# A change to a kernel

A Trainium2 kernel in raw Bass. Each change is traced through the code before it is run; then its result is given, and at the end why.

## The inputs

From the reference program:

~~~python
D_MODEL = 1024
BATCH = 1
SEQ = 128
DEPTH = 2
DEC_BATCH = 1
DEC_SEQ = 256
PAST_LEN = 128
GRID_W = 64
BRANCH_W = 512
N_BRANCH = 4
H_A = 4
DH_A = 128
MLSTM_CHUNK = 128
H_B = 8
DH_B = 64
NA_ROWS = 8
NA_COLS = 16
NA_QCB = 16
NA_KSPAN = 32
H_C = 8
KV_C = 2
DH_C = 64
SWA_WINDOW = 128
SWA_BLK = 128
H_D = 4
DH_D = 64
QBLK = 128
N_GROUPS = 4
EXP_PER_GROUP = 4
N_EXPERTS = N_GROUPS * EXP_PER_GROUP
TOP_K_INNER = 2
D_EXPERT = 256
ROPE_BASE = 10000.0
EPS = 1e-6
IN_SPLITS = (H_A * DH_A, H_A * DH_A, H_A * DH_A, H_A * DH_A, 2 * H_A, 2 * H_A,
             H_B * DH_B, H_B * DH_B, H_B * DH_B,
             H_C * DH_C, KV_C * DH_C, KV_C * DH_C,
             H_D * 2 * DH_D, H_D * 2 * DH_D, H_D * 2 * DH_D,
             N_BRANCH * D_MODEL)
N_IN = sum(IN_SPLITS)
kernel_name = 'hybrid_diffusion_trunk_step'
F32 = jnp.float32
~~~

The reference program's inputs, by name, type and shape:

~~~text
x_prompt: float32 [1, 128, 1024]
x_sample: float32 [1, 256, 1024]
cache_nat_k: float32 [1, 2, 128, 8, 64]
cache_nat_v: float32 [1, 2, 128, 8, 64]
cache_swa_k: float32 [1, 2, 128, 2, 64]
cache_swa_v: float32 [1, 2, 128, 2, 64]
cache_diff_k: float32 [1, 2, 128, 4, 128]
cache_diff_v: float32 [1, 2, 128, 4, 128]
state_mlstm_C: float32 [1, 2, 2, 4, 128, 128]
state_mlstm_n: float32 [1, 2, 2, 4, 128]
state_mlstm_m: float32 [1, 2, 2, 4]
c: float32 [1, 1024]
c_ctx: float32 [1024]
norm_mix: float32 [2, 1024]
norm_ffn: float32 [2, 1024]
norm_final: float32 [1024]
w_mod: float32 [2, 1024, 6144]
b_mod: float32 [2, 6144]
w_in: float32 [2, 1024, 10000]
mlstm_i_bias: float32 [2, 2, 4]
mlstm_f_bias: float32 [2, 2, 4]
mlstm_norm: float32 [2, 512]
nat_rpb: float32 [2, 8, 15, 31]
swa_sink: float32 [2, 8]
diff_lq1: float32 [2, 64]
diff_lk1: float32 [2, 64]
diff_lq2: float32 [2, 64]
diff_lk2: float32 [2, 64]
diff_subln: float32 [2, 128]
w_branch: float32 [2, 4, 512, 1024]
w_out: float32 [2, 1024, 1024]
router_group: float32 [2, 1024, 4]
router_expert: float32 [2, 1024, 16]
w_exp_gate: float32 [2, 16, 1024, 256]
w_exp_up: float32 [2, 16, 1024, 256]
w_exp_down: float32 [2, 16, 256, 1024]
~~~

## The kernel

This version passes the check below. Parts that the changes do not touch are left out, as marked.

~~~python
from contextlib import ExitStack
import numpy as np
import concourse.bass as bass
from concourse import mybir
F32 = mybir.dt.float32
F32R = mybir.dt.float32r
ALU = mybir.AluOpType
ACT = mybir.ActivationFunctionType
AX = mybir.AxisListType.X
P = 128
D = 1024
DEPTH = 2
T_LAT, T_CTX, PAST = 256, 128, 128
TILES = (T_LAT + T_CTX) // P
# ... lines 15 to 20 left out
KD = D // P
EPS = 1e-6
NEG = -1e30
CHUNKS = [("proj", s, 512, 4) for s in ("Aq", "Ak", "Av", "Ao", "Cq")]
# ... lines 25 to 30 left out
CHUNK_NO = {c[1] if c[0] == "proj" else c[:2]: i for i, c in enumerate(CHUNKS)}
GEMM = []
for _c, (_kind, _arg, _w, _nu) in enumerate(CHUNKS):
    GEMM += [(_c, _i, _nu) for _i in range(_nu)]
NG = len(GEMM)
FIRST_UNIT = {}
# ... lines 37 to 39 left out
LAST_UNIT = {c: FIRST_UNIT[c] + CHUNKS[c][3] - 1 for c in FIRST_UNIT}
GRP = 4
NT = GRP + (TILES * P - GRP) // P
OVER = NT - GRP
UNITS = [(_e, _u) for _e in (0, 1) for _u in range(4)] + [(0, 4), (0, 5)]
# ... lines 45 to 50 left out
UT = len(UNITS)
NMOD = 6 * KD
MQ = 4
# ... lines 54 to 57 left out
AU = [(ty, t, j) for ty in "BCD" for t in range(TILES) for j in range(4)]
ROPE = [("C", "q", 0), ("C", "q", 1), ("C", "k", 0), ("C", "k", 2), ("C", "k", 1),
        ("D", "q", 0), ("D", "q", 1), ("D", "k", 0), ("D", "k", 1)]
# ... lines 61 to 66 stand in the diff
        after[g] += steps
    put(0, ("dma", "stateC"))
# ... lines 69 to 100 left out
    for at, r in zip(ROPE_AFTER, ROPE):
# ... lines 102 to 125 left out
    for c in range(4):
        put(FIRST_UNIT[CHUNK_NO["branch", (3, 1)]], ("mt", c))
# ... lines 128 to 136 stand in the diff
    branch3 = steps.index(("gemm", FIRST_UNIT[CHUNK_NO["branch", (3, 0)]]))
    assert d_done < NG
# ... lines 139 to 145 stand in the diff
assert set(TP_NO) == set(TP)
STREAM = [s for s in SCHEDULE if s[0] in ("mod", "gemm")]
NU = len(STREAM) + GRP * UT
RAW = 6
# ... lines 150 to 158 stand in the diff
_o = 0
# ... lines 160 to 163 left out
class Signal:
    def __init__(self, handle, name, per_layer, unit=1, credit=0):
        self.handle, self.name, self.per_layer, self.unit, self.credit, self.n = handle, name, per_layer, unit, credit, 0
    def of(self, instruction):
        instruction.then_inc(self.handle, self.unit)
        self.n += 1
    def at(self, layer, index):
        return self.handle, self.value(layer, index)
# ... lines 172 to 178 stand in the diff
        def sb(name, shape, dt=F32):
            return ctx.enter_context(nc.sbuf_tensor(name, shape, dt))
        signals = {}
        def sg(name, unit=1, credit=0):
            h = ctx.enter_context(nc.semaphore(name))
            signals[name] = Signal(h, name, counts.get(name, 1000), unit, credit)
            return signals[name]
        raw = sb("raw", [P, RAW, 1024])
# ... lines 187 to 190 left out
        bhi0_at = (nc.sbuf_base + 31) // 32 * 32
# ... lines 192 to 200 left out
        qT = sb("qT", [P, 4, TILES * P])
        kT_at = (nc.sbuf_base + 31) // 32 * 32
        kT = sb("kT", [P, 4, TILES * P + PAST])
        ehi = nc.alloc_sbuf_tensor_at("ehi", [P, 2, TILES * P], F32R, offset=kT_at)
# ... lines 205 to 210 stand in the diff
        vc = sb("vc", [P, 512])
# ... lines 212 to 220 left out
        pcol = sb("pcol", [P, PCOLS])
        prow = sb("prow", [P, PROWS])
# ... lines 223 to 228 stand in the diff
        tri = sb("tri", [P, 2, P])
# ... lines 230 to 257 left out
        mrow = kdup[:, 0].rearrange("p a b n -> p (a b n)")
# ... lines 259 to 267 left out
        gact = sig[:, :, :].rearrange("p t n -> p (t n)")[:, TILES * DEXP:].rearrange("p (t n) -> p t n", t=TILES)
# ... lines 269 to 274 stand in the diff
        G = ctx.enter_context(nc.psum_tensor("G", [P, 3, 512], F32))
        S = ctx.enter_context(nc.psum_tensor("S", [P, 2, 512], F32))
        T = ctx.enter_context(nc.psum_tensor("T", [P, 2, 512], F32))
        O = ctx.enter_context(nc.psum_tensor("O", [P, 512], F32))
        w_in = [sg(f"w_in{i}", 16) for i in range(RAW)]
        w_more = [sg(f"w_more{i}", 16) for i in range(RING - RAW)]
# ... lines 281 to 284 left out
        ev_act = sg("ev_act")
# ... lines 286 to 291 stand in the diff
        hf_dve, hh_act, hl_dve = sg("hf_dve"), sg("hh_act"), sg("hl_dve")
# ... lines 293 to 299 stand in the diff
        mc_act, ct_dve, m_out = sg("mc_act"), sg("ct_dve"), sg("m_out", 16)
        ct_in = sg("ct_in", 16)
# ... lines 302 to 308 stand in the diff
        to_pe, th_act, tl_dve = sg("to_pe"), sg("th_act"), sg("tl_dve")
        lam_dve, lam_act = sg("lam_dve"), sg("lam_act")
        gt_pe, gr_act, g_out, g_in = sg("gt_pe"), sg("gr_act"), sg("g_out", 16), sg("g_in", 16)
        mt_pe, mh_act, ml_dve = sg("mt_pe"), sg("mh_act"), sg("ml_dve")
# ... lines 313 to 324 left out
        layer_end = sg("layer_end", credit=1)
# ... lines 326 to 338 left out
        def unit_done(g):
            c, i, n = GEMM[g]
            if i == n - 1:
                return tile_pe, TILES * c + TILES - 1
            return unit_pe, g - c
        def evacuated(c, t):
            if CHUNKS[c][0] in ("proj", "gate"):
                return ev_act, TILES * sum(CHUNKS[i][0] in ("proj", "gate") for i in range(c)) + t
            return ev_dve, TILES * sum(CHUNKS[i][0] not in ("proj", "gate") for i in range(c)) + t
# ... lines 348 to 358 left out
        def load_bias(act, l, b):
# ... lines 360 to 363 left out
            else:
                for m in range(2):
# ... lines 366 to 372 stand in the diff
            gl, el = rt[:, :, 0:4], rt[:, :, 4:20]
# ... lines 374 to 386 left out
            two, size, tiles, base, first, diff, slot = (rw[:, 1, 60:64], rw[:, 0, 60:64], rw[:, 0, 64:68], rw[:, 0, 68:72],
# ... lines 388 to 393 left out
            for t in range(TILES):
# ... lines 395 to 400 stand in the diff
                       gsel[:, t].unsqueeze(2).to_broadcast([P, 4, 4]), ALU.mult))
# ... lines 402 to 414 left out
            own(tt(sel2, sel2, b4(rw[:, :, 4:5]), ALU.mult))
# ... lines 416 to 421 stand in the diff
            own(V.tensor_scalar(tiles, tiles, 128.0, None, ALU.mult))
# ... lines 423 to 445 left out
        def _(sp):
            rows = a["tokens"]
            for dst, src in ((ident[:, :], a["ident"]), (tri[:, :, :], a["tri"]), (cmask[:, :, :], a["cmask"]),
# ... lines 449 to 454 stand in the diff
                gs = [None if s[0] == "mod" else s[1] for s in STREAM]
                def released(p):
# ... lines 457 to 463 stand in the diff
                    w_in[p % RAW].of(sp.dma_start(raw[:, p % RAW, :], a["units"][bass.ds(l * NU + p, 1), :, :]
# ... lines 465 to 467 left out
                for p in range(RAW):
                    released(p - RAW)
# ... lines 470 to 487 stand in the diff
                    elif s == ("experts",):
                        def expert_load(n, block):
                            r = n % RING
                            w = w_more[r] if r < RAW else w_in[r - RAW]
                            w.of(sp.dma_start(
                                expert_raw(n), a["units"][bass.ds(block + (l * NU + len(STREAM) + n % RAW), 1), :, :]
# ... lines 494 to 510 stand in the diff
                        def next_block(i, k, block):
                            for n in range(k * RAW, (k + 1) * RAW):
                                sp.wait_ge(*e_lo.in_tile(l, i, UT, n))
# ... lines 514 to 529 left out
            sp.wait_ge(layer_end.handle, DEPTH + 1)
            sp.dma_start(yacc[:, 0, :], a["norm_final"].partition_broadcast(P)).then_inc(fin_gain_in, 16)
            for t in range(TILES):
                sp.wait_ge(fin_y_dve, t + 1)
                sp.dma_start(out["tokens"][t], xn[:, t, :]).then_inc(fin_out, 16)
            sp.wait_ge(fin_out, 16 * TILES)
            for s, n in ((kv_out["B"], 2), (kv_out["C"], 2), (kv_out["D"], 2), (m_out, 6), (x_saved, 1), (g_out, 2)):
                sp.wait_ge(s.handle, 16 * n * DEPTH)
        @block.gpsimd
        def _(pool):
# ... lines 540 to 544 left out
            pool.memset(dummy[:, 0:1], 0.0).then_inc(lo_done.handle, RAW)
            pool.memset(dummy[:, 9:10], 0.0).then_inc(e_unit.handle, RAW)
            pool.memset(dummy[:, 10:11], 0.0).then_inc(e_lo.handle, RAW)
# ... lines 548 to 554 stand in the diff
                chain = [0]
                def need(s, i):
                    pool.wait_ge(s.handle, s.value(l, i))
                def own(ins):
                    pool_ord.of(ins)
                    chain[0] += 1
                    pool.wait_ge(*pool_ord.at(l, chain[0] - 1))
                def carry(c=0):
                    nc.gpsimd.tensor_tensor(dummy[:, c:c + 1], ones[:, 0:1], ones[:, 0:1], ALU.mult)
                def split(g):
                    pool.wait_ge(*hi_done.at(l, g))
                    k = g % CONV
                    lo_done.of(nc.gpsimd.tensor_tensor(wlo[:, k, :], raw[:, POS_OF[g] % RAW, :], whi[:, k, :].bitcast(F32),
                                                       ALU.subtract))
# ... lines 569 to 571 left out
                    return nc.gpsimd.tensor_tensor(dst, dst, cval[:, 0, 0:width], ALU.pow)
# ... lines 573 to 586 stand in the diff
# ... lines 587 to 643 left out
                    elif s == ("experts",):
# ... lines 645 to 647 left out
                        def rows_out(i):
# ... lines 649 to 651 left out
                            pool.wait_ge(y_out.handle, y_out.value(l, 0) + i * 16)
                            yo_free.of(nc.gpsimd.tensor_tensor(dummy[:, 12:13], ones[:, 0:1], ones[:, 0:1], ALU.mult))
                        def rows_in(i):
# ... lines 655 to 660 stand in the diff
# ... lines 661 to 676 left out
            nc.gpsimd.tensor_scalar(st[:, 0:3], st[:, 0:3], 1.0 / D, EPS, ALU.mult, ALU.add).then_inc(fin_rstd_pool, 1)
# ... lines 678 to 680 left out
        def _(act):
# ... lines 682 to 687 stand in the diff
                    act.wait_ge(s.handle, s.value(l, i))
                def own(ins):
                    act_ord.of(ins)
                    chain[0] += 1
                    act.wait_ge(*act_ord.at(l, chain[0] - 1))
                def split(g):
                    p = POS_OF[g]
                    w = w_in[p % RAW]
                    act.wait_ge(w.handle, w.value(l, p // RAW))
                    if g >= CONV:
                        need(*unit_done(g - CONV))
# ... lines 699 to 705 stand in the diff
                def rows_high(hf, i):
                    act.wait_ge(*q_t.in_tile(l, i, 2, hf))
# ... lines 708 to 714 left out
                def small_out(i, w):
                    act.wait_ge(*sp_pe.at(l, i))
                    sp_act.of(nc.scalar.activation(prob[0:w, 0, 0, :], O[0:w, 0:384], ACT.Copy))
                for s in SCHEDULE:
# ... lines 719 to 724 stand in the diff
                        for t in range(TILES):
                            if w == 1:
# ... lines 727 to 735 stand in the diff
                                                            .rearrange("p (t n) -> p t n", t=TILES), ACT.Copy))
# ... lines 737 to 745 left out
                    elif s[0] == "gemm":
# ... lines 747 to 751 left out
                        if i == n - 1 and kind in ("proj", "gate"):
                            for t in range(TILES):
# ... lines 754 to 764 left out
                                else:
# ... lines 766 to 768 left out
                                    if t == 0 and arg == "Bq":
                                        act.wait_ge(*rope_dve.at(l, 4))
# ... lines 771 to 811 left out
                    elif s == ("prepare",):
                        act.wait_ge(*par_in.at(l, 2))
                        smh_act.of(nc.scalar.activation(smhi[:, :, :], small[:, :, :], ACT.Copy))
                        act.wait_ge(*lam_dve.at(l, 0))
# ... lines 816 to 824 stand in the diff
# ... lines 825 to 829 left out
                    elif s[0] == "tp":
                        ty, w, j = s[1:]
                        i = TP_NO[ty, w, j]
                        act.wait_ge(*tp_pe.at(l, i))
# ... lines 834 to 890 left out
                    elif s[0] == "pv":
# ... lines 892 to 896 left out
                        else:
                            n = TYPES.index(ty)
                            if u == 12:
                                need(kv_out["B"], 1)
                                act.wait_ge(*rope_dve.at(l, 8))
# ... lines 902 to 904 left out
                    elif s == ("hn", 0):
                        act.wait_ge(*mh_dve.at(l, MU.index((1, 2))))
# ... lines 907 to 921 left out
                    elif s[0] == "mt":
                        c = s[1]
                        act.wait_ge(*mt_pe.at(l, c))
# ... lines 925 to 933 stand in the diff
                        rows_high(1, 0)
                    elif s == ("experts",):
                        def one_tile(i, last):
                            def tanh(e):
                                act.wait_ge(*e_unit.in_tile(l, i, UT, GATED[e]))
# ... lines 939 to 955 left out
                            act.wait_ge(*e_unit.in_tile(l, i, UT, UT - 1))
# ... lines 957 to 962 left out
            act.wait_ge(layer_end.handle, DEPTH + 1)
# ... lines 964 to 967 left out
        def _(pe):
            pe.wait_ge(const_in, 16 * NCONST)
# ... lines 970 to 975 stand in the diff
                    if i > passed.get(s.name, -1):
                        passed[s.name] = i
                        pe.wait_ge(s.handle, s.value(l, i))
                read = {b: None for b in ("S0", "S1", "T0", "T1", "O")}
                def free(*banks):
                    last = {}
                    for b in banks:
                        if read[b] is not None:
                            sgl, i = read[b]
                            last[sgl.name] = (sgl, max(i, last.get(sgl.name, (sgl, i))[1]))
                    for sgl, i in last.values():
                        need(sgl, i)
                def three(dst, st_hi, st_lo, mv_hi, mv_lo, start, stop):
# ... lines 989 to 998 stand in the diff
                        if j % MQ == 0:
                            free("O")
# ... lines 1001 to 1003 left out
                        for k in range(KD):
                            for q in range(MQ):
                                mm = nc.tensor.matmul(O[32 * q:32 * q + 32, c0:c0 + P], cond[:, k, :],
                                                      raw[:, MODPOS[j - MQ + 1 + q] % RAW, k * P:(k + 1) * P],
                                                      start=(k == 0), stop=(k == KD - 1))
# ... lines 1009 to 1022 stand in the diff
                            need(hf_dve, KD + c)
                            free(f"S{c % 2}")
                            for t in range(TILES):
                                mm = nc.tensor.transpose(S[:, c % 2, t * P:(t + 1) * P],
# ... lines 1027 to 1032 stand in the diff
                            free(f"T{c % 2}")
# ... lines 1034 to 1038 left out
                            if w and c:
# ... lines 1040 to 1045 stand in the diff
                        kind, arg, width, _ = CHUNKS[c]
# ... lines 1047 to 1071 left out
                    elif s == ("mgate",) or s == ("route",):
# ... lines 1073 to 1085 left out
                        if w == 16:
                            mg_pe.of(mm)
# ... lines 1088 to 1098 stand in the diff
                        for t in range(TILES):
# ... lines 1100 to 1251 left out
                    elif s[0] == "to":
# ... lines 1253 to 1255 left out
                        for t in range(TILES):
                            mm = nc.tensor.transpose(T[:, j % 2, t * P:(t + 1) * P],
                                                     slot["AD"[i] + "q"][:, t, j * P:(j + 1) * P], ident[:, :])
# ... lines 1259 to 1265 stand in the diff
                        read["T1"] = (gr_act, s[1])
# ... lines 1267 to 1276 left out
                    elif s == ("experts",):
                        def gate_up(i, e, u):
                            n = UNITS.index((e, u))
                            pe.wait_ge(*e_lo.in_tile(l, i, UT, n))
# ... lines 1281 to 1286 left out
                        def down(i, e, f):
                            n = UNITS.index((e, 4 + f))
                            pe.wait_ge(*e_lo.in_tile(l, i, UT, n))
# ... lines 1290 to 1303 left out
                        def turn(i):
                            pe.wait_ge(hs_in.handle, hs_in.value(l, 0) + (i - 1) * 16)
# ... lines 1306 to 1310 left out
                        def one_tile(i, last):
                            pe.wait_ge(*q_lo.in_tile(l, i, 2, 1))
                            for n, (e, u) in enumerate(UNITS):
# ... lines 1314 to 1323 left out
                                if n in TURN_HID:
# ... lines 1325 to 1331 stand in the diff
                        for hf in range(2):
                            for c in range(4):
                                for t in range(TILES):
                                    mm = nc.tensor.matmul((T[:, 1, :], G[:, 2, :])[hf][:, c * P:(c + 1) * P],
# ... lines 1336 to 1341 stand in the diff
                                                  start=(t == 0), stop=(t == TILES - 1))
# ... lines 1343 to 1347 left out
        def _(dve):
# ... lines 1349 to 1353 left out
            nc.vector.tensor_scalar(cond[:, :, :], cond_t, 0.5, None, ALU.mult).then_inc(cond_dve, 1)
            nc.vector.memset(dummy[:, 2:3], 0.0).then_inc(layer_end.handle, 1)
            nc.vector.memset(dummy[:, 4:5], 0.0).then_inc(e_hid.handle, 2)
# ... lines 1357 to 1362 stand in the diff
                    dve.wait_ge(s.handle, s.value(l, i))
                def own(*instructions):
                    for ins in instructions:
                        dve_ord.of(ins)
                        chain[0] += 1
                    dve.wait_ge(*dve_ord.at(l, chain[0] - 1))
                V = nc.vector
                def tt(o, i0, i1, op):
                    return V.tensor_tensor(o, i0, i1, op)
                def heads(ap):
# ... lines 1373 to 1378 stand in the diff
                def rows_low(hf, i):
                    dve.wait_ge(*q_hi.in_tile(l, i, 2, hf))
                    c4 = slice(4 * hf, 4 * hf + 4)
                    q_lo.of(tt(hlo[:, c4, 0:P], (T[:, 1, :], G[:, 2, :])[hf].rearrange("p (c n) -> p c n", c=4),
                               hhi[:, c4, 0:P].bitcast(F32), ALU.subtract))
                for s in SCHEDULE:
                    if s == ("prepare",):
# ... lines 1386 to 1392 left out
                        own(tt(lam[:, 5:6], lam[:, 4:5], row("lam", 0, 1), ALU.subtract))
# ... lines 1394 to 1413 stand in the diff
                        def low(c):
# ... lines 1415 to 1431 left out
                    elif s[0] == "gemm":
# ... lines 1433 to 1446 left out
                        if i == n - 1 and kind == "wout":
                            dve.wait_ge(*g_in.at(l, 1))
                            for t in range(TILES):
                                dve.wait_ge(*tile_pe.at(l, TILES * c + t))
                                if arg == 0:
                                    dve.wait_ge(*x_in.at(l, 0))
                                    dve.wait_ge(*ev_pool.at(l, pooled(CHUNK_NO["branch", (3, 1)], t)))
# ... lines 1454 to 1651 left out
# ... lines 1652 to 1658 stand in the diff
# ... lines 1659 to 1727 left out
def _stream(i):
    units = np.empty((DEPTH, NU, P, 1024), np.float32)
    o = {}
    at = 0
# ... lines 1732 to 1769 left out
def _layout(i):
# ... lines 1771 to 1774 left out
    pcol = np.concatenate([cols(i["norm_mix"]), cols(i["norm_ffn"]), cols(i["b_mod"]),
# ... lines 1776 to 1797 left out
    cond = np.zeros((P, KD, 32), np.float32)
# ... lines 1799 to 1831 left out
~~~

## The check

Each version is built for the chip and then run in the instruction-level simulator with its race detector on. The run must end, and the outputs must be finite and agree with the reference within bounds. A version can fail by a data race, a semaphore race, a deadlock, NaN or inf, wrong values, a read of memory that it has not written, or a refusal by the build. The simulator fills memory that was never written with NaN and refuses most reads of bytes that still belong to an earlier tile. The race detector takes semaphore waits and drains, with what follows from them, as order. Queue order serves between TensorE's matmuls and transposes, except in the row-tile case below; on another engine it does not order a compute instruction's write after an earlier compute instruction's read, whatever the distance. It also counts as data races, when nothing orders them, two engines on one PSUM bank and 32-partition quadrant, reads included; two matmuls from different row tiles of one tiling mode into one bank and quadrant; and two Pool instructions in which different Q7 cores both read or both write the same 16 partitions, the cores being counted from each operand's start partition. A wait on an engine's compute instruction covers its earlier compute instructions. Most reads of SBUF or PSUM bytes last written under another tensor's name are refused, padding included.

## Change 1, to the kernel above

~~~diff
--- before.py
+++ after.py
@@ -61,6 +61,8 @@
 ROPE_AFTER = (20, 21, 22, 22, 23, 43, 45, 47, 49)
 BIASED = [u for u, (ty, t, j) in enumerate(AU) if ty in "BC" and t < 2]
 SMALL = 36
+NEXT = 2 * KD
+assert DEPTH == 2
 def schedule():
     after = {g: [] for g in range(-1, NG)}
     def put(g, *steps):
@@ -128,9 +130,7 @@
     for c in range(4, 8):
         put(FIRST_UNIT[CHUNK_NO["wout", 0]] + 1, ("mt", c))
     put(max(d_done, LAST_UNIT[CHUNK_NO["gate", (3, 0)]]), ("dma", "loadX"))
-    steps = [("mod", j) for j in range(4)] + [("dma", "params")] + [("mod", j) for j in range(4, 8)]
-    steps += [("modv", 0), ("modt", 0)]
-    steps += [("mod", j) for j in range(8, 16)] + [("modv", 1), ("modt", 1), ("dma", "saveX"), ("norm", 0), ("prepare",)]
+    steps = [("dma", "params"), ("dma", "saveX"), ("norm", 0), ("prepare",)]
     for g in range(NG):
         steps.append(("gemm", g))
         steps += after[g]
@@ -139,7 +139,7 @@
     late = [s for s in steps[branch3:] if s in [("to", 1, i) for i in range(4)] or s in (("hn", 1), ("hr", 1)) or
             (s[0] in ("sc", "sn", "pt", "pv") and s[1] >= 24)]
     steps = steps[:branch3] + late + [s for s in steps[branch3:] if s not in late]
-    steps += [("norm", 1), ("route",), ("experts",), ("end",)]
+    steps += [("norm", 1)] + [("mod", j) for j in range(NEXT)] + [("route",), ("experts",), ("end",)]
     return steps
 SCHEDULE = schedule()
 TP_NO = {s[1:]: i for i, s in enumerate(s for s in SCHEDULE if s[0] == "tp")}
@@ -150,9 +150,11 @@
 RING = 2 * RAW
 CONV = 3
 NBLOCK = OVER * UT // RAW
-assert UT % RING == 0 and len(STREAM) % RAW == 0 and NG % CONV == 0 and UT % CONV == 0
+assert UT % RING == 0 and NG % CONV == 0 and UT % CONV == 0
 POS_OF = [p for p, s in enumerate(STREAM) if s[0] == "gemm"]
-MODPOS = [p for p, s in enumerate(STREAM) if s[0] == "mod"]
+MODPOS = {s[1]: p for p, s in enumerate(STREAM) if s[0] == "mod"}
+RINGN = len(STREAM) - NEXT
+assert all(MODPOS[j] == RINGN + j for j in range(NEXT))
 PC_NMIX, PC_NFFN, PC_BMOD, PC_N = 0, KD, 2 * KD, 2 * KD + NMOD
 PCOLS = PC_N + 2 * H_A
 ROWS = {}
@@ -172,7 +174,7 @@
     def in_tile(self, layer, tile, per_tile, index):
         return self.handle, (layer * NT + tile) * per_tile + (index + 1 + self.credit)
     def value(self, layer, index):
-        return (layer * self.per_layer + (index + 1 + self.credit)) * self.unit
+        return layer * (self.per_layer * self.unit) + (index + 1 + self.credit) * self.unit
 def program(nc, a, out, counts):
     ctx = ExitStack()
     with ctx:
@@ -205,6 +207,7 @@
         elo = nc.alloc_sbuf_tensor_at("elo", [P, 2, TILES * P], F32R, offset=kT_at + 4 * 2 * TILES * P)
         hn = nc.alloc_sbuf_tensor_at("hn", [P, TILES, ROW], F32, offset=bhi0_at)
         hs = nc.alloc_sbuf_tensor_at("hs", [P, ROW], F32, offset=bhi0_at + 4 * (TILES + 1) * D)
+        spare = nc.alloc_sbuf_tensor_at("spare", [P, 2, D], F32, offset=bhi0_at + 4 * (TILES + 1) * D)
         yo = nc.alloc_sbuf_tensor_at("yo", [P, D], F32, offset=pB_at)
         h_sorted = nc.dram_tensor("h_sorted", (NT * P, ROW), F32, kind="Internal").ap()
         y_sorted = nc.dram_tensor("y_sorted", (NT * P, D), F32, kind="Internal").ap()
@@ -223,6 +226,7 @@
         cT = sb("cT", [P, 2 * H_A, DH_A])
         modc = sb("modc", [P, 6, KD, 2])
         acol = sb("acol", [P, KD, 2])
+        modn = sb("modn", [P, NEXT, 2])
         cond = sb("cond", [P, KD, 32])
         grow = sb("grow", [16, P])
         ident = sb("ident", [P, P])
@@ -269,6 +273,11 @@
         more = [yacc[:, t, :] for t in range(TILES)]
         more += [pB[:, :, :, :].rearrange("p a t n -> p (a t n)")[:, (1 + i) * D:(2 + i) * D] for i in range(TILES)]
         assert len(more) == RING - RAW
+        kTf, qTf = kT[:, :, :].rearrange("p j n -> p (j n)"), qT[:, :, :].rearrange("p j n -> p (j n)")
+        home = [kTf[:, 0:D], kTf[:, D:2 * D], qTf[:, 0:D], spare[:, 0, :], spare[:, 1, :]]
+        home += [raw[:, r, :] for r in (2, 3, 4, 5, 0, 1)]
+        home += home[0:5]
+        assert len(home) == NEXT
         def row(name, lo=0, hi=None):
             s, e = ROWS[name]
             return prow[:, s + lo:(s + hi if hi is not None else e)]
@@ -286,6 +295,9 @@
         ev_dve = sg("ev_dve")
         ev_pool = sg("ev_pool")
         mod_pe, mod_act, modt_pe, mod_dve = sg("mod_pe"), sg("mod_act"), sg("modt_pe"), sg("mod_dve")
+        nx_in = [sg(f"nx_in{q}", 16, credit=MQ) for q in range(NEXT // MQ)]
+        nx_pe, nx_act, nxt_pe, nx_dve = (sg("nx_pe", credit=NEXT), sg("nx_act", credit=2), sg("nxt_pe", credit=2),
+                                         sg("nx_dve", credit=2))
         par_in, x_saved, x_in = sg("par_in", 16), sg("x_saved", 16), sg("x_in", 16)
         sq_act, rstd_pool, xn_dve, nt_pe = sg("sq_act"), sg("rstd_pool"), sg("xn_dve"), sg("nt_pe")
         xn_act, hl_pool = sg("xn_act"), sg("hl_pool")
@@ -293,7 +305,7 @@
         smh_act, sml_dve = sg("smh_act"), sg("sml_dve")
         mg_pe, mg_dve, ln_act, lf_dve = sg("mg_pe"), sg("mg_dve"), sg("ln_act"), sg("lf_dve")
         mb_pe, cc_dve = sg("mb_pe"), sg("cc_dve")
-        tp_pe, tp_act, rope_dve = sg("tp_pe"), sg("tp_act"), sg("rope_dve")
+        tp_pe, tp_act, rope_dve = sg("tp_pe"), sg("tp_act", 2), sg("rope_dve")
         diag_pool, m1_pe, mmax_dve, mexp_act, ms_dve = (sg("diag_pool"), sg("m1_pe"), sg("mmax_dve"), sg("mexp_act"),
                                                         sg("ms_dve"))
         kw_pool, m2_pe, sT_act, m3_pe, mh_dve = sg("kw_pool"), sg("m2_pe"), sg("sT_act"), sg("m3_pe"), sg("mh_dve")
@@ -302,7 +314,7 @@
         bz_pool = sg("bz_pool")
         keys_in, vals_in, bias_in = sg("keys_in", 16), sg("vals_in", 16), sg("bias_in", 16)
         kv_out = {ty: sg(f"kv_out{ty}", 16) for ty in "BCD"}
-        sc_pe, sa_dve, nm_dve, ex_act, pn_dve = sg("sc_pe"), sg("sa_dve"), sg("nm_dve"), sg("ex_act"), sg("pn_dve")
+        sc_pe, sa_dve, nm_dve, ex_act, pn_dve = sg("sc_pe"), sg("sa_dve", 3), sg("nm_dve"), sg("ex_act"), sg("pn_dve")
         pt_pe, pa_act, pb_dve, pv_pe = sg("pt_pe"), sg("pa_act"), sg("pb_dve"), sg("pv_pe")
         oh_act, ol_dve, yd_act = sg("oh_act"), sg("ol_dve"), sg("yd_act")
         hs_dve, hr_pool, tanh_act, hn_dve = sg("hs_dve"), sg("hr_pool"), sg("tanh_act"), sg("hn_dve")
@@ -366,7 +378,7 @@
                     bias_in.of(act.dma_start(bias[:, m, 0:T_LAT], a["swa_mask"][t]))
         def bias_index(b):
             return b if b < 8 else (9 if b < 12 else 11)
-        def route(dve, need, own, tt, rows_low):
+        def route(dve, need, own, tt, rows_low, next_mods):
             V = nc.vector
             need(rt_pe, 0)
             own(V.tensor_copy(rt[:, :, :], O[:, 0:60].rearrange("p (t n) -> p t n", t=TILES)))
@@ -395,6 +407,7 @@
                 ins = V.tensor_scalar(sel[:, t, :], order[:, 4 + NT:4 + NT + P], cum[:, t, 0:1], gsel[:, t, 0:1],
                                       ALU.is_equal, ALU.mult)
             sel_dve.of(ins)
+            next_mods(0)
             prod = rw[:, :, 32:48].rearrange("p t (g e) -> p t g e", g=4)
             for t in range(TILES):
                 own(tt(prod[:, t], el[:, t].rearrange("p (g e) -> p g e", g=4),
@@ -416,6 +429,7 @@
             own(tt(sel1, sel1, sel2, ALU.add))
             gates_dve.of(tt(hn[:, :, D:ROW], sel1, b4(rw[:, :, 15:16]), ALU.mult))
             rows_low(1)
+            next_mods(1)
             at = order[:, 4:4 + GRP]
             own(V.tensor_scalar(tiles, size, 128.5, None, ALU.is_gt))
             own(V.scalar_tensor_tensor(tiles, size, 256.5, tiles, ALU.is_gt, ALU.add))
@@ -449,6 +463,13 @@
                              (rope_t[:, :, :], a["rope"]), (cond[:, :, :], a["cond"]),
                              (order[:, :], a["order"]), (x[:, 0, :], rows[0]), (x[:, 1, :], rows[1]), (x[:, 2, :], rows[2])):
                 sp.dma_start(dst, src).then_inc(const_in, 16)
+            def next_mod(j, layer):
+                return sp.dma_start(home[j], a["units"][layer * NU + RINGN + j])
+            for j in range(NEXT):
+                if j in (11, 15):
+                    sp.wait_ge(nx_pe.handle, MQ if j == 11 else 2 * MQ)
+                next_mod(j, 0).then_inc(nx_in[j // MQ].handle, 16)
+            sp.wait_ge(nx_pe.handle, 3 * MQ)
             with sp.Fori(0, DEPTH) as l:
                 def need(s, i):
                     sp.wait_ge(s.handle, s.value(l, i))
@@ -457,7 +478,7 @@
                     if p < 0:
                         sp.wait_ge(*e_lo.in_tile(l, 0, UT, p))
                     elif gs[p] is None:
-                        sp.wait_ge(*mod_pe.at(l, STREAM[p][1]))
+                        sp.wait_ge(*mod_pe.at(l, STREAM[p][1] - NEXT))
                     else:
                         sp.wait_ge(*lo_done.at(l, gs[p]))
                 def load(p):
@@ -470,18 +491,18 @@
                     load(p)
                 p = 0
                 for s in SCHEDULE:
-                    if s[0] in ("mod", "gemm"):
-                        if p + RAW < len(STREAM):
+                    if s[0] in ("mod", "gemm") and p < RINGN:
+                        if p + RAW < RINGN:
                             released(p)
                             load(p + RAW)
                         p += 1
                     elif s == ("dma", "params"):
-                        sp.wait_ge(*layer_end.at(l, -1))
                         par_in.of(sp.dma_start(pcol[:, :], layer_of("pcol").rearrange("a p n -> p (a n)")))
                         par_in.of(sp.dma_start(prow[:, :], layer_of("prow").rearrange("a n -> (a n)").partition_broadcast(P)))
                         par_in.of(sp.dma_start(small[:, :, :], layer_of("small").rearrange("a p k n -> p (a k) n")))
                         sp.wait_ge(const_in, 16 * NCONST)
                     elif s == ("dma", "saveX"):
+                        sp.wait_ge(*layer_end.at(l, -1))
                         x_saved.of(sp.dma_start(a["x_scratch"].rearrange("t p n -> p t n"), x))
                     elif s == ("dma", "stateC"):
                         ct_in.of(sp.dma_start(cT[:, :, :], layer_of("state_C").rearrange("a p h n -> p (a h) n")))
@@ -494,17 +515,32 @@
                                 .rearrange("a p n -> p (a n)")))
                         def block_at(b):
                             return sp.value_load(gidx[0:1, b:b + 1], min_val=0, max_val=GRP * UT - RAW)
+                        def next_layer(j):
+                            nx_in[j // MQ].of(next_mod(j, DEPTH - 1))
+                        need(sc_pe, len(AU) - 1)
+                        for j in range(3):
+                            next_layer(j)
+                        need(*unit_done(LAST_UNIT[CHUNK_NO["branch", (3, 1)]]))
+                        for j in range(3, 5):
+                            next_layer(j)
+                        need(mt_pe, 3)
                         need(kv_out["D"], 1)
-                        sp.wait_ge(*tp_pe.at(l, TP_NO["D", "k", 3]))
-                        sp.wait_ge(*mt_pe.at(l, 3))
                         for n in range(TILES):
                             expert_load(n, 0)
-                        for r in range(RAW):
-                            released(len(STREAM) - RAW + r)
-                            expert_load(RAW + r, RAW)
+                        for j in range(5, 11):
+                            released(max(p for p in range(RINGN) if p % RAW == (2, 3, 4, 5, 0, 1)[j - 5]))
+                            next_layer(j)
+                        need(nx_pe, MQ - 1)
+                        for j in range(11, 15):
+                            next_layer(j)
                         need(nt_pe, 2 * KD - 1)
                         for n in range(TILES, RAW):
                             expert_load(n, 0)
+                        need(nx_pe, 2 * MQ - 1)
+                        next_layer(15)
+                        need(nx_pe, 3 * MQ - 1)
+                        for r in range(RAW):
+                            expert_load(RAW + r, RAW)
                         need(*evacuated(CHUNK_NO["wout", 1], TILES - 1))
                         sp.wait_ge(*g_out.at(l, 1))
                         load_gate(sp, 1)
@@ -548,7 +584,7 @@
             pool.memset(dummy[:, 11:12], 0.0).then_inc(yo_free.handle, 1)
             pool.memset(zeros, 0.0).then_inc(zero_pool, 1)
             pool.wait_ge(zero_pool, 1)
-            pool.wait_ge(mod_pe.handle, 12)
+            pool.wait_ge(nx_pe.handle, NEXT)
             for i in range(NT):
                 pool.dma_start(h_sorted[i * P:(i + 1) * P, :], zeros).then_inc(zero_out, 16)
             with pool.Fori(0, DEPTH) as l:
@@ -573,14 +609,14 @@
                 first = True
                 for s in SCHEDULE:
                     if s[0] == "norm":
+                        if s[1] == 0:
+                            split(0)
+                            split(1)
                         pool.wait_ge(*sq_act.at(l, 3 * s[1] + 2))
                         if first:
                             pool.wait_ge(start_dve, 6)
                             first = False
                         rstd_pool.of(rstd(st[:, 0:3], st[:, 0:3], D, 3, None))
-                        if s[1] == 0:
-                            split(0)
-                            split(1)
                         for c in range(1, KD, 2):
                             pool.wait_ge(*hf_dve.at(l, KD * s[1] + c))
                             pool.wait_ge(*hh_act.at(l, KD * s[1] + c))
@@ -655,6 +691,7 @@
                             carry(13)
                             hs_in.of(nc.gpsimd.dma_start(hs[:, :], h_sorted[bass.ds(i * P, P), :]))
                         pool.wait_ge(*h_out.at(l, TILES - 1))
+                        pool.wait_ge(*nx_pe.at(l, NEXT - 1))
                         rows_in(1)
                         with pool.Fori(0, NT - 2) as i:
                             pool.wait_ge(*e_hid.in_tile(l, i, GRP, GRP - 1))
@@ -682,6 +719,11 @@
             act.wait_ge(const_in, 16 * NCONST)
             nc.scalar.activation(cond_t, cond[:, :, :], ACT.Tanh, scale=0.5).then_inc(cond_act, 1)
             nc.scalar.activation(dummy[:, 1:2], ident[:, 0:1], ACT.Copy).then_inc(hi_done.handle, RAW)
+            for h in range(2):
+                act.wait_ge(nx_pe.handle, (h + 1) * KD)
+                if h:
+                    act.wait_ge(nxt_pe.handle, h)
+                nc.scalar.activation(mrow, G[:, h, 0:2 * P], ACT.Copy).then_inc(nx_act.handle, 1)
             with act.Fori(0, DEPTH) as l:
                 chain = [0]
                 def need(s, i):
@@ -699,7 +741,7 @@
                     hi_done.of(nc.scalar.activation(whi[:, g % CONV, :], raw[:, p % RAW, :], ACT.Copy))
                 def high(i, n):
                     r = n % RING
-                    w, first = (w_more[r], 0) if r < RAW else (w_in[r - RAW], len(STREAM) // RAW)
+                    w, first = (w_more[r], 0) if r < RAW else (w_in[r - RAW], len(range(r - RAW, RINGN, RAW)))
                     act.wait_ge(w.handle, w.value(l, first + n // RING) + i * (16 * (UT // RING)))
                     act.wait_ge(*e_unit.in_tile(l, i, UT, n - CONV))
                     hi_done.of(nc.scalar.activation(whi[:, n % CONV, :], expert_raw(n), ACT.Copy))
@@ -719,6 +761,8 @@
                     if s[0] == "norm":
                         w = s[1]
                         if w == 0:
+                            split(0)
+                            split(1)
                             act.wait_ge(layer_end.handle, layer_end.value(l, -1))
                         else:
                             need(kv_out["B"], 1)
@@ -727,9 +771,6 @@
                                 act.wait_ge(*ev_pool.at(l, pooled(CHUNK_NO["wout", 1], t)))
                             sq_act.of(nc.scalar.activation(xn[:, t, :], x[:, t, :], ACT.Square,
                                                            accum_out=st[:, t:t + 1]))
-                        if w == 0:
-                            split(0)
-                            split(1)
                         def back(c):
                             act.wait_ge(*nb_pe.at(l, c))
                             nb_act.of(nc.scalar.activation(hn[:, :, c * P:(c + 1) * P], S[:, c % 2, 0:384]
@@ -816,9 +857,9 @@
                         lam_act.of(nc.scalar.activation(lam[:, 2:4], lam[:, 0:2], ACT.Exp))
                     elif s[0] == "modv":
                         g = s[1]
-                        act.wait_ge(*mod_pe.at(l, KD * g + KD - 1))
-                        if g:
-                            act.wait_ge(*modt_pe.at(l, g - 1))
+                        act.wait_ge(*mod_pe.at(l, KD * g + KD - 1 - NEXT))
+                        if g > 2:
+                            act.wait_ge(*modt_pe.at(l, g - 3))
                         if g == 2:
                             act.wait_ge(*tp_pe.at(l, TP_NO["C", "k", 1]))
                         mod_act.of(nc.scalar.activation(mrow, O[:, 256:512], ACT.Copy))
@@ -925,9 +966,16 @@
                         mh_act.of(nc.scalar.activation(hhi[:, c, :], T[:, c % 2, 0:384], ACT.Copy, scale=0.5))
                     elif s == ("route",):
                         need(*unit_done(NG - 1))
+                        def next_rows(h):
+                            act.wait_ge(*nx_pe.at(l, KD * h + KD - 1))
+                            if h:
+                                act.wait_ge(*nxt_pe.at(l, 0))
+                            nx_act.of(nc.scalar.activation(mrow, G[:, h, 0:2 * P], ACT.Copy))
                         for n in range(3):
                             high(0, n)
+                        next_rows(0)
                         small_out(1, 20)
+                        next_rows(1)
                         rows_high(0, 0)
                         act.wait_ge(*rt_dve.at(l, 0))
                         rt_act.of(nc.scalar.activation(rw[:, :, 0:5], rw[:, :, 8:13], ACT.Exp))
@@ -970,6 +1018,25 @@
             nc.tensor.transpose(T[:, 0, 0:P], ident[:, :], ident[:, :]).then_inc(unit_pe.handle, CONV)
             pe.wait_ge(start_dve, 1)
             pe.wait_ge(cond_dve, 2)
+            def next_quad(q, signal):
+                for k in range(KD):
+                    for i in range(MQ):
+                        mm = nc.tensor.matmul(G[32 * i:32 * i + 32, q // 2, P * (q % 2):P * (q % 2 + 1)], cond[:, k, :],
+                                              home[MQ * q + i][:, k * P:(k + 1) * P], start=(k == 0), stop=(k == KD - 1))
+                        if k == KD - 1:
+                            signal(mm)
+            def next_turned(h):
+                for b in range(2):
+                    mm = nc.tensor.transpose(T[:, 0, (2 * h + b) * P:(2 * h + b + 1) * P], mrow[:, b * P:(b + 1) * P],
+                                             ident[:, :])
+                return mm
+            for q in range(NEXT // MQ):
+                pe.wait_ge(nx_in[q].handle, 16 * MQ)
+                next_quad(q, lambda mm: mm.then_inc(nx_pe.handle, 1))
+                if q % 2:
+                    pe.wait_ge(nx_act.handle, q // 2 + 1)
+                    next_turned(q // 2).then_inc(nxt_pe.handle, 1)
+            pe.wait_ge(nx_dve.handle, 2)
             with pe.Fori(0, DEPTH) as l:
                 passed = {}
                 def need(s, i):
@@ -989,10 +1056,18 @@
                     nc.tensor.matmul(dst, st_hi, mv_hi, start=start, stop=False)
                     nc.tensor.matmul(dst, st_hi, mv_lo, start=False, stop=False)
                     return nc.tensor.matmul(dst, st_lo, mv_hi, start=False, stop=stop)
+                def quad(q):
+                    need(nx_in[q], MQ - 1)
+                    next_quad(q, nx_pe.of)
+                def turned(h):
+                    need(nx_act, h)
+                    nxt_pe.of(next_turned(h))
                 pe.wait_ge(*yo_act.in_tile(l, 0, 1, -1))
                 for s in SCHEDULE:
                     if s[0] == "mod":
                         j = s[1]
+                        if j < NEXT:
+                            continue
                         p = MODPOS[j]
                         w = w_in[p % RAW]
                         pe.wait_ge(w.handle, w.value(l, p // RAW))
@@ -1009,14 +1084,14 @@
                                 if k == KD - 1:
                                     mod_pe.of(mm)
                     elif s[0] == "modv":
-                        read["O"] = (mod_act, s[1])
+                        read["O"] = (mod_act, s[1] - 2)
                     elif s[0] == "modt":
-                        need(mod_act, s[1])
+                        need(mod_act, s[1] - 2)
                         free("T1")
                         for b in range(2):
                             mm = nc.tensor.transpose(T[:, 1, b * P:(b + 1) * P], mrow[:, b * P:(b + 1) * P], ident[:, :])
                         modt_pe.of(mm)
-                        read["T1"] = (mod_dve, s[1])
+                        read["T1"] = (mod_dve, s[1] - 2)
                     elif s[0] == "norm":
                         w = s[1]
                         def back(c):
@@ -1027,6 +1102,9 @@
                                                          probT[:, c % 2, 0, t * P:(t + 1) * P], ident[:, :])
                             nb_pe.of(mm)
                             read[f"S{c % 2}"] = (nb_act, c)
+                        if w:
+                            need(*evacuated(CHUNK_NO["wout", 1], 0))
+                            quad(0)
                         need(xn_dve, 2 * w + 1)
                         need(xn_act, w)
                         for c in range(KD):
@@ -1040,6 +1118,7 @@
                                 back(c - 1)
                         if w:
                             back(KD - 1)
+                            quad(1)
                     elif s[0] == "gemm":
                         g = s[1]
                         c, i, n = GEMM[g]
@@ -1088,11 +1167,16 @@
                             read["O"] = (mg_dve, 0)
                         else:
                             rt_pe.of(mm)
+                            need(*evacuated(CHUNK_NO["wout", 1], 1))
+                            quad(2)
                             need(rg_dve, 0)
                             for o, m in ((128, tri[:, 0, :]), (140, ones[:, :])):
                                 mm = nc.tensor.matmul(O[:, o:o + 12].rearrange("p (t n) -> p t n", t=TILES), m,
                                                       rw[:, :, 16:20], start=True, stop=True)
                             rc_pe.of(mm)
+                            free("T0")
+                            turned(0)
+                            quad(3)
                     elif s == ("mcum",):
                         need(lf_dve, 0)
                         free("O")
@@ -1259,7 +1343,7 @@
                         to_pe.of(mm)
                         read[f"T{j % 2}"] = (tl_dve, 4 * i + j)
                     elif s[0] == "gt":
-                        need(mod_dve, 2 if s[1] == 0 else 5)
+                        need(mod_dve, 3 * s[1])
                         free("T1")
                         gt_pe.of(nc.tensor.transpose(T[0:16, 1, 0:P], modc[:, 2 + 3 * s[1], :, :]
                                                      .rearrange("p j c -> p (j c)"), ident[:, :]))
@@ -1325,7 +1409,7 @@
                                     turn_hid(i, TURN_HID.index(n))
                                 if n == TURN_NEXT and not last:
                                     turn(i + 1)
-                        free("T0", "T1", "S0", "S1", "O")
+                        free("T1", "S0", "S1", "O")
                         need(*evacuated(CHUNK_NO["wout", 1], 2))
                         need(nb_act, KD - 1)
                         need(sel_dve, 0)
@@ -1336,6 +1420,7 @@
                                                           hn[:, t, (4 * hf + c) * P:(4 * hf + c + 1) * P], sel[:, t, :],
                                                           start=(t == 0), stop=(t == TILES - 1))
                             q_t.of(mm)
+                        turned(1)
                         need(gates_dve, 0)
                         for t in range(TILES):
                             mm = nc.tensor.matmul(O[:, 0:GRP], sel[:, t, :], hn[:, t, D:ROW],
@@ -1357,6 +1442,12 @@
             nc.vector.memset(dummy[:, 5:6], 0.0).then_inc(e_hl.handle, 1)
             nc.vector.memset(dummy[:, 6:7], 0.0).then_inc(yo_act.handle, 1)
             dve.wait_ge(start_dve, 8)
+            def next_cols(h):
+                return nc.vector.tensor_copy(modn[:, KD * h:KD * h + KD, :],
+                                             T[:, 0, 2 * P * h:2 * P * (h + 1)].rearrange("p (j c) -> p j c", c=32)[:, :, 0:2])
+            for h in range(2):
+                dve.wait_ge(nxt_pe.handle, h + 1)
+                next_cols(h).then_inc(nx_dve.handle, 1)
             with dve.Fori(0, DEPTH) as l:
                 chain = [0]
                 def need(s, i):
@@ -1373,6 +1464,12 @@
                     return ap.rearrange("p (h n) -> p h n", h=4)
                 def wide(col4):
                     return col4.unsqueeze(2).to_broadcast([P, 4, P])
+                def gains(g, o):
+                    own(V.tensor_scalar(acol[:, :, :], modc[:, g, :, :], 1.0, None, ALU.add))
+                    own(tt(acol[:, :, :], acol[:, :, :], pcol[:, o:o + KD].unsqueeze(2).to_broadcast([P, KD, 2]), ALU.mult))
+                def next_mods(h):
+                    need(nxt_pe, h)
+                    nx_dve.of(next_cols(h))
                 def unit_low(i, n):
                     dve.wait_ge(hi_done.handle, hi_done.value(l, NG + n) + i * UT)
                     e_lo.of(tt(wlo[:, n % CONV, :], expert_raw(n), whi[:, n % CONV, :].bitcast(F32), ALU.subtract))
@@ -1394,20 +1491,21 @@
                         own(V.tensor_copy(mst[:, 0:8], row("m0")))
                     elif s[0] == "modt":
                         g = s[1]
-                        if g == 0:
-                            dve.wait_ge(*par_in.at(l, 2))
-                        dve.wait_ge(*modt_pe.at(l, g))
+                        dve.wait_ge(*modt_pe.at(l, g - 2))
                         b = pcol[:, PC_BMOD + KD * g:PC_BMOD + KD * (g + 1)]
                         mod_dve.of(tt(modc[:, g, :, :], T[:, 1, 0:256].rearrange("p (j c) -> p j c", c=32)[:, :, 0:2],
                                       b.unsqueeze(2).to_broadcast([P, KD, 2]), ALU.add))
-                        if g in (1, 4):
-                            dve.wait_ge(*mod_dve.at(l, g))
-                            o = PC_NMIX if g == 1 else PC_NFFN
-                            own(V.tensor_scalar(acol[:, :, :], modc[:, g, :, :], 1.0, None, ALU.add))
-                            own(tt(acol[:, :, :], acol[:, :, :],
-                                   pcol[:, o:o + KD].unsqueeze(2).to_broadcast([P, KD, 2]), ALU.mult))
+                        if g == 4:
+                            dve.wait_ge(*mod_dve.at(l, g - 2))
+                            gains(g, PC_NFFN)
                     elif s[0] == "norm":
                         w = s[1]
+                        if w == 0:
+                            dve.wait_ge(*par_in.at(l, 2))
+                            dve.wait_ge(*nx_dve.at(l, -1))
+                            own(tt(modc[:, 0:2, :, :].rearrange("p g j c -> p (g j) c"), modn[:, :, :],
+                                   pcol[:, PC_BMOD:PC_BMOD + NEXT].unsqueeze(2).to_broadcast([P, NEXT, 2]), ALU.add))
+                            gains(1, PC_NMIX)
                         dve.wait_ge(*rstd_pool.at(l, w))
                         for t in (0, 2):
                             xn_dve.of(V.tensor_scalar(xn[:, t, :], x[:, t, :], st[:, t:t + 1], None, ALU.mult))
@@ -1652,7 +1750,7 @@
                     elif s == ("route",):
                         for n in range(3):
                             unit_low(0, n)
-                        route(dve, need, own, tt, lambda hf: rows_low(hf, 0))
+                        route(dve, need, own, tt, lambda hf: rows_low(hf, 0), next_mods)
                     elif s == ("experts",):
                         def one_tile(i, last):
                             def hidden(e):
~~~

### Trace

1. Hunks in order.
- `NEXT = 16`; mods 0..15 leave the layer start and follow `("norm", 1)`; `MODPOS` becomes a dict; `RINGN = len(STREAM) - 16`.
- `Signal.value` is regrouped.
- New `spare` (aliases `hs`), `modn`, `home` (kT, qT, spare, raw slots 2,3,4,5,0,1, first five again).
- New signals `nx_in[0..3]`, `nx_pe`, `nx_act`, `nxt_pe`, `nx_dve`; `tp_act` gets unit 2, `sa_dve` unit 3.
- SP: prologue loads; `layer_end` wait moves from params to saveX; next-layer loads in experts.
- Pool, ACT: `split(0/1)` hoisted; new `nx_pe` waits; `mrow` copies from G.
- PE: `next_quad` into G banks 0, 1; `next_turned` into T0; mod indices shift by 16 or 2; `"T0"` leaves `free`.
- DVE: `next_cols`, `gains`, `modn` add at norm 0.

2. `value` is algebraically unchanged: layer·per_layer·unit + (index+1+credit)·unit. With units 2 and 3, `of` increments by `unit` and `at` scales alike. Raw waits on `tp_act` or `sa_dve` handles are not printed.

3. Prologue, SP against PE. Loads j=0..10 go to distinct homes. j=11 reuses home[0] after `nx_pe >= 4` (quad 0 done; it read homes 0..3, covering j=11..14). j=15 reuses home[4] after `nx_pe >= 8`. The raw slots are homes 5..10, read by quads 1 and 2; `sp.wait_ge(nx_pe.handle, 3 * MQ)` precedes the ring loads. Each `nx_in[q]` reaches 64 only with all four of its DMAs. Closed.

4. Prologue PSUM. Quads 0, 1 write G bank 0, quads 2, 3 bank 1, each a 32-partition column tile with K=128, so one row tile. Quad 1's `start` clears written-bits only; quad 0's group is finished. ACT reads bank 0 at `nx_pe >= 8`; PE then blocks on `nx_act >= 1`. The second `mrow` write waits `nxt_pe >= 1`. Transposes for h=0 write T0 columns 0:256, for h=1 columns 256:512. DVE `next_cols(0)` reads T0 columns 0:256 after `nxt_pe >= 1`. Does the h=1 transpose wait for that read? PE before it: `pe.wait_ge(nx_in[2])`, `nx_in[3]`, `pe.wait_ge(nx_act.handle, 2)`. ACT's second copy waits `nx_pe >= 16` and `nxt_pe >= 1`. SP's loads wait only on `nx_pe`. `pe.wait_ge(nx_dve.handle, 2)` comes after the loop. No chain includes `nx_dve >= 1`. The Trainium skill, "PSUM — Partial Sum Buffer", states that two engines on one bank and quadrant collide even at disjoint columns. The check counts this as a data race.

5. Test of step 4. Both accesses span all 128 partitions of bank T0: `T[:, 0, (2 * h + b) * P:...]` written by PE and `T[:, 0, 2 * P * h:2 * P * (h + 1)]` read by DVE. The chain ACT ← DVE has `cond_dve`, `start_dve`, all before `next_cols(0)` in DVE's queue. So DVE's read of h=0 and PE's write of h=1 are unordered by any printed wait. In time they lie far apart: two quads of 32 fp32 matmuls separate them. The detector works on semaphores, and the check counts no distance. The finding stands on the printed lines: the PE prologue and ACT prologue are printed whole.

6. Same pair in the loop. `turned(0)` at route, `next_mods(0)` on DVE follows `sel_dve.of(ins)`. `turned(1)` at experts has `need(sel_dve, 0)` earlier, which precedes `next_mods(0)` in DVE's queue, and `need(nx_act, 1)`. `need(gates_dve, 0)`, which would cover `next_mods(0)`, comes after `turned(1)`. ACT's `next_rows(1)` waits `nx_pe.at(l, 15)` and `nxt_pe.at(l, 0)`; `small_out(1, 20)` waits `sp_pe`; `high(0, n)` waits on `e_unit`. None reaches DVE past `next_mods(0)`. The same bank conflict recurs in each layer.

7. Counts in the loop. `nx_pe`: per layer 16, credit 16; `need(nx_pe, 3)` at l=0 is 20, quad 0 of that layer. `nx_in[q]`: per layer 4, `need(.., 3)` is (3+1+4)·16 = 128 at l=0, 192 at l=1. `nx_dve.at(l, -1)` is 2 at l=0, 4 at l=1. These agree with the increments. `mod_pe.at(l, j - NEXT)`, `mod_act s-2`, `mod_dve 3 * s[1]` (g=2 → 0, g=5 → 3) match the four remaining groups.

8. Deadlock test in experts. SP: loads 0..4, `need(mt_pe, 3)`, loads 5..10 after `released`, `need(nx_pe, MQ - 1)`, loads 11..14, `need(nt_pe, 15)`, expert loads 3..5, `need(nx_pe, 7)`, load 15, `need(nx_pe, 11)`, expert loads 6..11. PE: quad 0 and 1 in norm 1, quad 2 and 3 in route. ACT at route: `high(0, 0..2)` needs `w_more[0..2]`, issued early. `turned(0)` needs `next_rows(0)`, after those and `nx_pe` 8; satisfied. Quad 3 needs load 15, which needs quad 1 only. No cycle appears.

9. Params without `layer_end`. At l=1 SP reaches params after layer 0's experts block. `pcol` readers such as `gains(4, PC_NFFN)` and the `modt` adds are earlier than the events SP waits on in experts. Some `small` and `prow` readers and the tail of SP's experts waits are left out.

10. Aliases. `spare` is DMA-written under its own name before PE reads it. `hs` is rewritten by `rows_in(1)` after `pool.wait_ge(*nx_pe.at(l, NEXT - 1))`. kT homes against `ehi`/`elo`: quad 3 precedes PE's expert work in queue; the writers' waits are left out. kT is 4·512 = 2048 columns, two homes; qT 1536, one home. G bank reuse: `need(*evacuated(wout 1, 0))` guards bank 0 and `(.., 1)` bank 1; which bank wout tile 2 uses matches G[:, 2] in the printed expert lines. The prologue's quad 3 reads of kT, qT, spare precede every loop instruction on PE.

11. Hoisted splits. ACT `split(0)` before `layer_end` waits `w_in` only; `whi` slots 0, 1 were last read by PE's experts of the previous layer, and ACT's last tile waits `e_unit ... UT - 1`. Pool's split follows `hi_done`; that carries the order to `wlo` for PE's reads. The ordering against DVE's `unit_low` writes follows through `e_lo` to PE. Closed.

12. Weighing. The build shows no illegal operand, space grows by 128 bytes, and no cycle was found. The first fault met is in the prologue: PE's h=1 transpose into bank T0 is unordered with DVE's `next_cols(0)` read of the same bank and quadrants, with a repeat at `turned(1)` in each layer. The forecast is a data race reported as a PSUM bank conflict.

Verdict before the run: it fails with a data race (chance of passing: 22 in 100).

### Result

The version failed with a data race.

~~~text
PsumBankConflict: PSUM bank conflict (core 0): PE WRITE(T) and the earlier DVE READ(T) both use PSUM bank 5, partitions 0-31, and nothing orders them: the earlier instruction is DVE instruction #7 and engine PE is only synchronized with DVE instructions through #2.
Prior Instruction I-10728 : DVE TensorCopy wait:S[nxt_pe]>=1 out=[dt.float32@modn_set:[[32, 128], [1, 16]]] in=[dt.float32@T_set:[[1024, 128], [32, 8], [1, 2]]]  update:S[nx_dve]++1
Current Instruction I-5762 :  PE Matmult wait:S[nx_act]>=2 out=[dt.float32@T_set+256:[[1024, 128], [1, 128]]] in=[dt.float32@ident_set:[[128, 128], [1, 128]], dt.float32@kdup_set:[[768, 128], [1, 128]]] start_tensor_calc=True stop_tensor_calc=True is_transpose=True tile_size=(128, 128) tile_position=(0, 0) 
~~~

## Trying a fix

Steps 4 to 6 found this: PE's Matmult writes `T_set+256` after `nx_act` 2, DVE's TensorCopy #7 is `next_cols(0)`, and PE knows DVE only through #2. Both `next_turned(1)` sites need the first `nx_dve`; `q_lo` likewise misses `next_cols(1)`, so `next_mods(1)` should precede `rows_low(1)`.

~~~diff
--- before.py
+++ after.py
@@ -429,6 +429,6 @@
             own(tt(sel1, sel1, sel2, ALU.add))
             gates_dve.of(tt(hn[:, :, D:ROW], sel1, b4(rw[:, :, 15:16]), ALU.mult))
+            next_mods(1)
             rows_low(1)
-            next_mods(1)
             at = order[:, 4:4 + GRP]
             own(V.tensor_scalar(tiles, size, 128.5, None, ALU.is_gt))
@@ -1036,4 +1036,6 @@
                 if q % 2:
                     pe.wait_ge(nx_act.handle, q // 2 + 1)
+                    if q // 2:
+                        pe.wait_ge(nx_dve.handle, q // 2)
                     next_turned(q // 2).then_inc(nxt_pe.handle, 1)
             pe.wait_ge(nx_dve.handle, 2)
@@ -1062,4 +1064,6 @@
                 def turned(h):
                     need(nx_act, h)
+                    if h:
+                        need(nx_dve, h - 1)
                     nxt_pe.of(next_turned(h))
                 pe.wait_ge(*yo_act.in_tile(l, 0, 1, -1))
~~~

The prologue waits for `nx_dve` 1; the loop waits for 3 in layer 0 and 5 in layer 1. Each count comes from `next_cols(0)`, which needs only the earlier `turned(0)`, so no cycle appears. After the swap, PE's `q_lo` wait covers `next_cols(1)` before the expert tiles. No space or count changes. The remaining risk is a second fault in left-out lines, such as the order around `params` or the reused homes. Chance of passing: 62 in 100.

The patched version passed the check.

The run confirms that both waits and the swap together pass; it was not run on a chip. The waits cure the fault at both places. No run tested the swap alone: whether expert code writes T0 early enough to need it rests on left-out lines, and it puts `rows_low(1)` after the copy. The forecast's "needs only the earlier `turned(0)`" is false: in DVE's queue `next_mods(0)` follows the route steps through `sel_dve`, and the prologue's count follows `next_turned(0)`.

## Why change 1 failed

The rule comes from the check and from the Trainium skill, "PSUM — Partial Sum Buffer": two engines on one bank and quadrant collide even at disjoint columns. In the earlier kernel `free` guarded such banks through `read[...]`; the prologue runs outside that bookkeeping, and in the loop `turned(0)` enters no read of T0 in it and no `free("T0")` stands between it and `turned(1)`. On a chip an overlap would raise the collision error and could corrupt the read (not run). In the prologue two quads of matmuls stand between the two accesses; in the loop only the 24 matmuls that signal `q_t` stand between PE's wait on `sel_dve` and `turned(1)`. Neither orders the read before the write.

The trace in hindsight. Step 4 decided it, and step 5 held against the objection that the two accesses lie far apart in time. Step 6's second place, `turned(1)` against `next_mods(0)` in the loop, was not run by itself, because the check stopped in the prologue; the patched version orders it with `need(nx_dve, h - 1)`. Step 5 wrongly lays `cond_dve` and `start_dve` on ACT: none of the printed prologue waits on them is ACT's, and its conclusion stands. Step 8's "needs quad 1 only" leaves out the earlier waits in SP's queue, such as `need(nt_pe, 2 * KD - 1)`. Steps 2, 9 and 10 rested on left-out lines. Step 10's bank for wout tile 2 was inferred, and step 11's order leaned on unprinted expert code. The patched version leaves the code that those steps judged as it was, apart from the order of `next_mods(1)` and `rows_low(1)` and the two added waits, so its pass supports them, for the checker only.

To carry over. When two engines use one PSUM bank and 32-partition quadrant, check that a wait, or a chain of waits, orders the later access after the earlier one; disjoint columns do not separate them. A bank filled in halves by TensorE and emptied in halves by another engine is one such case. Check this in a prologue as well as in the loop.
